# A change to a kernel

A Trainium2 kernel in raw Bass. Each change is traced through the code before it is run; then its result is given, and at the end why.

## The inputs

From the reference program:

~~~python
D_MODEL = 1024
BATCH = 1
SEQ = 512
DEPTH = 1
GRID_W = 64
CTX_LEN = 256
N_MIXERS = 4
EPS = 1e-6
N_MOD = 6
FNET_GROUPS = 4
FNET_GROUP_DIM = D_MODEL // FNET_GROUPS
NA_HEADS = 16
NA_HEAD_DIM = D_MODEL // NA_HEADS
NA_WIN_ROWS = 8
NA_WIN_COLS = 16
SG_CHUNK = 128
SG_GROUPS = 4
SG_DIM = D_MODEL
SG_GROUP_DIM = SG_DIM // SG_GROUPS
ATT_HEADS = 16
ATT_KV_HEADS = 4
ATT_GROUP = ATT_HEADS // ATT_KV_HEADS
ATT_HEAD_DIM = D_MODEL // ATT_HEADS
ATT_Q_BLOCK = 128
ROPE_THETA = 10000.0
FFN_DIM = 2816
FFN_CONV = 3
CONV_WIDTH = D_MODEL
CONV_K = 3
RET_HEADS = 4
RET_QK_DIM = D_MODEL // RET_HEADS
RET_V_DIM = 2 * RET_QK_DIM
RET_QK = RET_HEADS * RET_QK_DIM
RET_V = RET_HEADS * RET_V_DIM
CHUNK = 128
ROPE_BASE = 10000.0
D_FF = -(-8 * D_MODEL // (3 * 256)) * 256
IN_SIZES = (CONV_WIDTH, CONV_WIDTH, CONV_WIDTH, RET_QK, RET_QK, RET_V, RET_V, D_MODEL, D_MODEL)
N_IN = sum(IN_SIZES)
_drawn_inputs = setup_inputs
def setup_inputs(seed=0):
    out = dict(first_inputs(seed))
    for name, value in second_inputs(seed + 1).items():
        if name != "x":
            out[name + "_2"] = value
    return out
def setup_inputs(seed=0):
    import zlib
    import numpy as np
    out = dict(_drawn_inputs(seed))
    spreads = {}
    factors = {'b_mod': 3.503,
     'g_norm_mix': 8.0,
     'g_norm_ffn': 6.199,
     'b_ffn_conv': 21.598,
     'g_ret_2': 3.775}
    for name, (base, spread) in spreads.items():
        noise = np.random.default_rng([zlib.crc32(name.encode()), seed]).standard_normal(out[name].shape)
        drawn = base * np.exp(spread * noise) if base else spread * noise
        out[name] = jnp.asarray(drawn.astype(out[name].dtype))
    for name, factor in factors.items():
        out[name] = (out[name] * factor).astype(out[name].dtype)
    return out
~~~

## The kernel

This version passes the check below. Parts that the changes do not touch are left out, as marked.

~~~python
from contextlib import ExitStack
import numpy as np
import concourse.bass as bass
from concourse import mybir
P = 128
D = 1024
T = 512
KT = D // P
TT = T // P
FF = 2816
FT = FF // P
GROUP = 256
# ... lines 13 to 24 left out
PAIR = 2
# ... lines 26 to 53 left out
HALVES = [slice(i * HALF, (i + 1) * HALF) for i in range(2)]
# ... lines 55 to 79 left out
F1, F2, F3, F4, F5, F6, F7 = range(7)
QUARTER = QUAD * P
A1, A2 = slice(0, QUARTER), slice(QUARTER, 2 * QUARTER)
PRODUCTS = {"first": (F1, F5, F2, F6, F7, F3, F4), "later": (F1, F6, F7, F5, F2, F3, F4)}
HI = {"first": ("copy", F5, F7, F2, F1, F6, F3, F4), "later": ("copy", F1, F6, F7, F5, F2, F3, F4)}
LO_POOL = {"first": (F7, F2, F5, F1, F4), "later": (F1, F7, F2, F4)}
LO_DVE = {"first": ("add6", F6, "add3", F3), "later": ("add6", F6, F5, "add3", F3)}
JOINED = ("u", "vw", "c1", "c2")
DOWN_PAIRS = 4
STD_UNITS = {0: (0, 0, KT), 1: (0, KT, KT), 2: (0, 2 * KT, FT - 2 * KT), 3: (1, 2 * KT, FT - 2 * KT),
# ... lines 90 to 97 left out
def std_panel(f, u, s):
    return DN[f] + PAIR * list(STD_UNITS).index(u) + s
# ... lines 100 to 129 left out
def counted(order, p, what):
    first, later_ = order["first"], order["later"]
    if is_first(p):
        return LOADED + BASE[1] * len(later_) + first.index(what) + 1
    if p[0] == 1:
        return LOADED + BASE[1] * len(later_) + len(first) + (number(p) - 1) * len(later_) + later_.index(what) + 1
    extra = len(first) - len(later_) if p[0] == 4 else 0
    return LOADED + turn(p) * len(later_) + extra + later_.index(what) + 1
def down_joined(f, j, what):
    at = {"u": 1, "w": 2, "v": 3, "x": 4, "c1": 6, "c2": 8}
    return LOADED + (BASE[3 + f] + PAIR * (j - 1)) * len(JOINED) + at[what]
def t_at(f, what, k):
    return T_MADE[3 + f] + T_ORDER.index((what, k)) + 1
def joined_at(p, what):
    return LOADED + turn(p) * len(JOINED) + JOINED.index(what) + 1
# ... lines 145 to 157 left out
def build(nc, t, out):
# ... lines 159 to 163 left out
    with ctx:
# ... lines 165 to 178 left out
        tmp = sb("tmp", [P, 7, T])
# ... lines 180 to 186 left out
        gain_ffn, gain_12 = sb("gain_ffn", [P, KT]), sb("gain_12", [P, KT])
# ... lines 188 to 191 left out
        ps = ctx.enter_context(nc.psum_tensor("ps", [P, 8, T], F32))
# ... lines 193 to 207 left out
        forms_hi = {F1: w_hi[:, 0, A1], F6: w_hi[:, 0, A2], F4: w_hi[:, 1, A1], F3: w_hi[:, 1, A2],
                   F5: gates_r[:, 12, :], F2: gates_r[:, 14, :], F7: rope_r[:, 0, :]}
        forms_lo = {F1: w_lo[:, 0, A1], F6: w_lo[:, 0, A2], F4: w_lo[:, 1, A1], F3: w_lo[:, 1, A2],
                   F5: gates_r[:, 13, :], F2: gates_r[:, 15, :], F7: rope_r[:, 1, :]}
        mix_forms = {F5: S_F5, F2: S_F2, F7: S_F7}
# ... lines 213 to 234 left out
        T_AT = [{F7: 0, F4: 1, F6: 2}, {F7: 0, F6: 1, F4: 2}, {F7: 0, F4: 1, F6: 2}]
# ... lines 236 to 241 left out
        def moving(f, form, k):
# ... lines 243 to 245 left out
                return t1_of(f, k)
            b, t_ = {F1: (k, HALVES[0]), F5: (k, HALVES[1]), F2: (QUAD + k, HALVES[0]), F3: (QUAD + k, HALVES[1])}[form]
            return act_hi[:, b, t_], act_lo[:, b, t_]
        def product_out(form, o):
            bank, half = {F1: (1, 0), F6: (7, 0), F2: ((4, 2)[o], 0), F3: ((4, 2)[o], 1), F7: ((5, 3)[o], 0), F5: ((5, 3)[o], 1),
                          F4: ((5, 3)[o], 0)}[form]
            return ps[:, bank, HALVES[half]]
        in_gates, in_act = [t_view(gates_r, s) for s in (0, 6)], [t_view(w, 0) for w in (act_hi, act_lo)]
# ... lines 254 to 262 stand in the diff
            return ps[:, bank:bank + 2, :].rearrange("p s t -> p (s t)")[:, HALF:4 * HALF].rearrange("p (i t) -> p i t", i=3)
        def down_t1(k):
            return tmp[:, k % 4 // 2, HALVES[k % 2]]
        def down_rows(k):
            a = k // QUAD * KT + k % QUAD
            return a, a + QUAD
        def down_moving(form, p, k):
            c = p[2]
# ... lines 271 to 274 left out
            row, t_ = {F1: (a, HALVES[0]), F5: (a, HALVES[1]), F2: (b, HALVES[0]), F3: (b, HALVES[1])}[form]
            return wide_hi[:, row, t_], wide_lo[:, row, t_]
        def down_bank(j):
            return (4, 2)[j % 2]
        def down_out(form, p):
            bank = down_bank(p[1] + 1)
            b, half = {F1: (1, 0), F6: (7, 0), F7: (1, 1), F5: (7, 1), F2: (bank, 0), F3: (bank, 1), F4: (bank + 1, 0)}[form]
# ... lines 282 to 328 left out
        def mod_done(c, m):
            if c == 0:
                return KT + m + 1 - SHIFT_POOL
            q = MOD_ORDER.index(c)
# ... lines 333 to 366 left out
        mod_step, shift_product, shift_summed = (sem(n) for n in ("mod_step", "shift_product", "shift_summed"))
# ... lines 368 to 373 left out
        res_squared, squares_added, norm_summed, norm_std, norm_rstd = (
            [sem(f"{n}{i}") for i in range(4)]
            for n in ("res_squared", "squares_added", "norm_summed", "norm_std", "norm_rstd"))
# ... lines 377 to 384 left out
        form_lo_dve, joined, half_copied, gained = mod_early_loaded
        t_summed, t_hi_made = dft_loaded
        t_ready = sem("t_ready")
        dn_done, dn_free = [sem("dn_done0"), sem("dn_done1")], [sem("dn_free0"), sem("dn_free1")]
# ... lines 389 to 408 left out
        def _(sp):
# ... lines 410 to 414 left out
            def panel(p, slot, src, blocks):
# ... lines 416 to 421 left out
                dst = raw[:, slot, :].rearrange("p (k n) -> p k n", k=blocks)
# ... lines 423 to 428 left out
            def mod_chunk(c, slots=range(MOD_SLOTS)):
                for i in slots:
                    m = MOD_STEPS * i
                    if c != 1:
                        sp.wait_ge(mod_step, mod_done(MOD_ORDER[MOD_ORDER.index(c) - 1], m + MOD_STEPS - 1))
# ... lines 434 to 513 left out
            def pair_free(p, s):
                if s == 0:
                    sp.wait_ge(form_lo_dve, counted(LO_DVE, p, "add3"))
                sp.wait_ge(form_lo_pool, counted(LO_POOL, p, F4 if s else F2))
            def down_units(f, name):
                for u in range(UNITS):
                    n = STRASSEN_UNITS.index(u) if u in STRASSEN_UNITS else None
                    j, k0, blocks = STD_UNITS[u] if n is None else (1 + n // 2, n % 2 * KT, KT)
                    for s in range(PAIR):
                        last = u - 2
                        if u < 2:
                            pair_free(pair_of(f, FT - 2 + u), s)
                        elif last in STD_UNITS:
                            sp.wait_ge(split_done, std_panel(f, last, s) + 1)
                        else:
                            pair_free(pair_of(3 + f, STRASSEN_UNITS.index(last)), s)
                        slot = unit_slot(f, u) + s
                        m = PAIR * j + s
                        sp.dma_start(raw[:, slot, 0:blocks * P].rearrange("p (k n) -> p k n", k=blocks),
# ... lines 533 to 541 stand in the diff
            with sp.Fori(1, EIGHT // 2) as i:
                for u in range(2):
                    up_panels(i * 2 + u, u)
            seven_panels(0)
            down_units(0, "w_ffn_down")
            def w_in_tile(off, j):
                return w_in[:, :, off + j * P:off + (j + 1) * P]
            def mix_panels():
                tiles = [(off, j) for j in range(2) for off in (XC, GC, GB)] + [(GA, g) for g in range(EIGHT_GATES)]
# ... lines 551 to 622 left out
        def _(pool):
# ... lines 624 to 651 left out
            def fnet_add(n):
                t_ = FNET_TILES[n][1]
                pool.wait_ge(res_squared[0], n + 1)
                pool.wait_ge(squares_added[0], n - 1)
                nc.gpsimd.tensor_tensor(tmp[:, 0, t_], tmp[:, 0, t_], tmp[:, 1, t_], ADD).then_inc(squares_added[0], 1)
# ... lines 657 to 688 left out
            def add7(p):
# ... lines 690 to 692 left out
                if not opening(p):
                    pool.wait_ge(form_lo_pool, counted(LO_POOL, earlier(p), F7))
                nc.gpsimd.tensor_tensor(sum7(p), g[:, A1], v[:, A1], ADD).then_inc(form_summed, 1)
            def form_lo_of(form, p):
                g, v = raw_pair(p)
                if form in (F7, F5):
                    pool.wait_ge(form_summed, LOADED + turn(p) * 2 + (2 if form == F7 else 1))
                pool.wait_ge(form_hi_made, counted(HI, p, form))
                src = {F1: g[:, A1], F2: g[:, A2], F4: v[:, A2], F7: sum7(p), F5: sum5(p)}[form]
# ... lines 702 to 704 left out
            def pool_period(p, more=True):
                form_lo_of(F1, later(p))
                form_lo_of(F7, later(p))
                form_lo_of(F2, later(p))
# ... lines 709 to 718 left out
            def pool_first(pair0):
# ... lines 720 to 726 left out
                form_lo_of(F1, pair0)
                form_lo_of(F7, pair0)
                form_lo_of(F2, pair0)
# ... lines 730 to 742 left out
            def pool_down(f):
                unit = [pair_of(3 + f, n) for n in range(6)]
                def forms(n, more=None):
                    for form in (F1, F7, F2):
                        form_lo_of(form, unit[n])
                    if more is not None:
                        add5(unit[more])
                        add7(unit[more])
                    form_lo_of(F4, unit[n])
# ... lines 752 to 758 left out
                forms(0, 1)
                forms(1, 2)
                forms(2, 3)
                forms(3)
# ... lines 763 to 767 left out
                forms(4, 5)
                forms(5)
# ... lines 770 to 790 left out
            form_lo_of(F7, pair0)
            form_lo_of(F2, pair0)
            form_lo_of(F5, pair0)
            form_lo_of(F1, pair0)
# ... lines 795 to 806 left out
        def _(pe):
# ... lines 808 to 817 left out
            def tile(o, p, two, a_hi, a_lo, ready=None, k=KT, part=0, parts=1, again=False, between=None):
                if part == 0 and p is not None:
                    pe.wait_ge(split_done, p + 1)
                opens = p is not None and not (isinstance(p, int) and p == 0) and part == 0 and not again
                for b in range(k):
# ... lines 823 to 826 left out
                    if between and b == between[0]:
                        between[1]()
# ... lines 829 to 880 left out
            def half_sums(i, bank):
                n = FNET_FULL + FNET_HALF * (i + 1)
                pe.wait_ge(squares_added[0], FNET_FULL - 1 + (FNET_HALF - 1) * (i + 1))
# ... lines 884 to 898 left out
            def norm(n, banks, tokens=slice(0, T)):
                pe.wait_ge(squares_added[n], KT - 1)
# ... lines 901 to 934 left out
            def seven_up(f):
# ... lines 936 to 943 left out
                def bank_free(form, p):
                    first, second = is_first(p), isinstance(p[1], int) and p == (1, 0, 1)
                    if first and form in (F6, F2, F5):
                        pe.wait_ge(act_ready[2], {F6: 8, F2: 5, F5: 6}[form])
                    elif first and form == F1:
                        pe.wait_ge(squares_added[2], KT - 2)
                    elif begins(p) and f == 2 and form == F1:
# ... lines 951 to 953 left out
                    elif begins(p) and form == F1:
# ... lines 955 to 959 left out
                    elif form == F1 and not first:
                        pe.wait_ge(half_copied, LOADED + turn(p))
                    elif form == F6:
                        pe.wait_ge(joined, joined_at(earlier(p), "u"))
                    elif f == 2 and form in (F7, F2):
                        mix_bank_free(form, number(p))
                    elif form == F7 and second:
                        pe.wait_ge(norm_std[2], 1)
                    elif form == F7 and not first:
                        pe.wait_ge(wide_ready[f], number(earlier(p, 2)) + 1)
                    elif form == F2 and not second:
                        pe.wait_ge(conv_step[f], gate_free_at(earlier(p, 2)))
                    elif form == F4:
                        pe.wait_ge(joined, joined_at(p, "vw"))
                def mix_bank_free(form, n):
                    kind, j = MIX_PAIRS[n - 2] if n >= 2 else (None, None)
                    value = form == F7
# ... lines 977 to 990 left out
                def pair(p):
                    first = is_first(p)
                    t0 = T_MADE[1]
                    ready = {F1: (act_ready[2], 0), F5: (t_ready, t0), F2: (act_ready[2], QUAD), F3: (act_ready[2], QUAD),
                             F6: (t_ready, t0 + QUAD), F7: (t_ready, t0 + QUAD), F4: (t_ready, t0 + QUAD)}
                    for form in PRODUCTS["first" if first else "later"]:
# ... lines 997 to 999 left out
                        if first and form == F7:
# ... lines 1001 to 1015 left out
                    for b in range(2):
                        c0 = i * HALF + b * P
                        ins = mm(token_sum(i, b), tmp[:, s, c0:c0 + P], ones[:, 0:1], start=s == 0, stop=stop)
                return ins
            def spread(i):
                for o in ((ps[:, 2, 0:HALF], ps[:, 0, HALF:T]), (ps[:, 1, HALF:T], ps[:, 3, 0:HALF]))[i]:
                    for b in range(2):
                        pe.wait_ge(norm_rstd[3], 3 * i + 2 + b)
# ... lines 1024 to 1034 stand in the diff
                        o = out[:, t_] if halved and b == 0 else out
                        ins = product(o, *w_block(s, b), wide_hi[:, k0 + b, t_], wide_lo[:, k0 + b, t_],
                                      start and b == 0, stop and b == n - 1, opens=b == 0 and i == 0 and not again)
                    if between and b == between[0]:
                        between[1]()
                return ins
            def strassen_unit(f, p):
                j, c = p[1] + 1, p[2]
                last_up = pair_of(f, FT - 1)
                for form in PRODUCTS["later"]:
# ... lines 1045 to 1048 left out
                    if c == 0 and j == 1 and form in (F1, F6):
                        pe.wait_ge(t_ready, t_at(f, "lo", 5 if form == F1 else 4))
                    elif c == 0 and form in (F1, F6):
                        pe.wait_ge(joined, down_joined(f, j - 1, "v" if form == F1 else "x"))
                    elif c == 0 and form in (F2, F4) and j == 2:
                        pe.wait_ge(t_ready, t_at(f, "lo", 7))
                        pe.wait_ge(dn_free[f], 1 if form == F2 else 2)
                    elif c == 0 and form in (F2, F4) and j == 3:
                        pe.wait_ge(dn_free[f], 3 if form == F2 else 4)
                    begun = j == 1 and form in (F2, F3, F4)
                    more = j == 2 and form in (F2, F3, F4)
                    for k in range(QUAD):
                        if j == 1 and form in (F6, F7, F4):
# ... lines 1062 to 1065 left out
                        ins = product(down_out(form, p), form_hi(form, p)[:, sl], form_lo(form, p)[:, sl], *down_moving(form, p, k),
                                      c == 0 and k == 0 and form in (F1, F6, F2, F4) and not begun, c == 1 and k == QUAD - 1 and form in (F7, F5, F3, F4) and not more)
                    ins.then_inc(product_done, 1)
            def down_strassen(f):
                for u in range(3):
                    for s in range(PAIR):
# ... lines 1072 to 1076 left out
                        ins = std_tile(f, u, s, ps[:, 4 + s, :], start=u == 0, stop=u == 2)
                        if u == 2:
                            ins.then_inc(dn_done[f], 1)
                pe.wait_ge(t_ready, t_at(f, "lo", 2))
                for s in range(PAIR):
                    std_tile(f, 3, s, ps[:, 2 + s, :], stop=False).then_inc(part_done, 1)
                for n in range(4):
                    strassen_unit(f, pair_of(3 + f, n))
                for s in range(PAIR):
                    std_tile(f, 8, s, ps[:, 4 + s, :], start=False, halved=s == 1).then_inc(part_done, 1)
                for n in range(4, 6):
                    strassen_unit(f, pair_of(3 + f, n))
# ... lines 1089 to 1103 stand in the diff
                spread(1)
# ... lines 1105 to 1118 stand in the diff
                         (act_ready[1], 0) if u == 0 else None).then_inc(mix_done, 1)
                if j == 0:
                    norm(1, [2, 3])
            conv_tiles(0)
            conv_tiles(1)
            for g in range(EIGHT_GATES):
                if g < 2:
                    pe.wait_ge(mix_step, (1, 5)[g])
                elif g < 4:
# ... lines 1128 to 1136 left out
            pe.wait_ge(joined, joined_at(last, "u"))
# ... lines 1138 to 1247 left out
        def _(act):
# ... lines 1249 to 1323 left out
            do(lgt[:, 0, :], dec, ACT.Abs).then_inc(act_chain, 1)
            act.wait_ge(act_chain, TT + 1)
            do(lgt[:, 1, :], lgt[:, 0, :], ACT.Exp, scale=-1.0).then_inc(lg_exp, 1)
            def load_sqrt():
                do(small[:, 6, 0:1], eps[:, :], ACT.Sqrt)
            halves = HALVES
            def square(n, m, tokens=slice(0, T)):
                if m >= 2:
# ... lines 1332 to 1340 stand in the diff
                do(square, res[:, m, :], ACT.Square).then_inc(res_squared[1], 1)
            def gained_hi(n, m, gain):
                hi_of(act_hi[:, m, :], res[:, m, :], norm_hi_made[n], scale=gain)
            def std(n, dst, bank, tokens=slice(0, T), count=1):
                act.wait_ge(norm_summed[n], count)
                do(dst[:, tokens], ps[:, bank, tokens], ACT.Sqrt, scale=1.0 / D, bias=eps[:, :]).then_inc(norm_std[n], 1)
            def token_copies(f, k):
                if k:
                    act.wait_ge(t_ready, T_MADE[f] + (2 * k if f else k))
# ... lines 1350 to 1365 left out
            def form_hi_of(form, p):
                g, v = raw_pair(p)
                if p[0] >= 3 and number(p) in (0, 4) and form in (F1, F6):
                    act.wait_ge(part_done, part_at(p[0] - 3, 3 if number(p) else 1))
                elif p[0] >= 3 and number(p) in (0, 4) and form in (F4, F3):
                    act.wait_ge(part_done, part_at(p[0] - 3, 4 if number(p) else 2))
                elif p[0] >= 3 and number(p) == 0:
                    act.wait_ge(product_done, counted(PRODUCTS, pair_of(p[0] - 3, FT - 1), form))
                elif not opening(p):
                    act.wait_ge(product_done, counted(PRODUCTS, earlier(p), form))
                elif form in (F1, F6):
                    act.wait_ge(panel_used, SEVEN[p[0]] - 1)
                elif form in (F4, F3) and is_first(p):
                    act.wait_ge(wo_done, KT)
                elif form in (F4, F3) and p[0] == 2:
                    act.wait_ge(gate_done, EIGHT_GATES)
                elif form in (F4, F3):
                    act.wait_ge(up_done, PAIR * EIGHT)
                if form in (F1, F2):
                    raw_pair_loaded(act, p, 0)
                elif form == F4:
                    raw_pair_loaded(act, p, 1)
                elif form == F7:
                    act.wait_ge(form_summed, LOADED + turn(p) * 2 + 2)
                elif form == F5 and is_first(p):
                    act.wait_ge(form_summed, LOADED + turn(p) * 2 + 1)
                elif form in (F5, F6):
                    act.wait_ge(form_lo_dve, counted(LO_DVE, p, "add6"))
                else:
                    act.wait_ge(form_lo_dve, counted(LO_DVE, p, "add3"))
                src = {F1: g[:, A1], F2: g[:, A2], F4: v[:, A2], F7: sum7(p), F5: sum5(p) if is_first(p) else sum5_psum, F6: sum6_psum(p),
                       F3: sum5_psum}[form]
                hi_of(form_hi(form, p), src, form_hi_made)
            def sum_copy(p):
                act.wait_ge(form_summed, LOADED + turn(p) * 2 + 1)
                if is_first(p):
                    act.wait_ge(merge_ready, 5)
                elif begins(p) and p[0] == 2:
                    act.wait_ge(t_ready, T_MADE[2] + 2 * QUAD)
                elif begins(p) and p[0] >= 3:
                    act.wait_ge(t_ready, t_at(p[0] - 3, "lo", 5))
                elif begins(p):
                    act.wait_ge(conv_step[0], gate_free_at(pair_of(0, EIGHT - 2)))
                else:
                    act.wait_ge(form_lo_dve, counted(LO_DVE, earlier(p), F3))
                do(sum5_psum, sum5(p), ACT.Identity).then_inc(form_hi_made, 1)
            def half_copy(p):
                act.wait_ge(product_done, counted(PRODUCTS, p, F1))
                if begins(p):
                    act.wait_ge(t_ready, T_MADE[p[0]] + 2 * QUAD)
                elif not is_first(p):
                    act.wait_ge(joined, joined_at(earlier(p), "c1"))
                do(part_q1, product_out(F1, p[2]), ACT.Identity).then_inc(half_copied, 1)
            def seven_conv(p):
                j = number(p)
                act.wait_ge(joined, joined_at(p, "c1"))
# ... lines 1422 to 1430 left out
            def act_period(p, make=True):
                form_hi_of(F4, p)
                if make:
                    sum_copy(later(p))
                half_copy(p)
                if make:
                    form_hi_of(F1, later(p))
# ... lines 1438 to 1441 left out
                if make:
                    for form in (F6, F7, F5, F2, F3):
                        form_hi_of(form, later(p))
# ... lines 1445 to 1476 left out
            def ffn_gate():
# ... lines 1478 to 1485 left out
                sum_copy(pair0)
                for form in (F1, F6, F7, F5):
                    form_hi_of(form, pair0)
                eight_silu(EIGHT - 1)
                form_hi_of(F2, pair0)
                for k in range(QUAD):
                    token_hi_late(0, k)
                form_hi_of(F3, pair0)
                eight_wide(EIGHT - 1)
                form_hi_of(F4, pair0)
                sum_copy(later(pair0))
                half_copy(pair0)
                for form in (F1, F6, F7, F5, F2, F3):
                    form_hi_of(form, later(pair0))
# ... lines 1500 to 1502 left out
            def fnet_square(n):
# ... lines 1504 to 1506 left out
                if 2 <= n <= FNET_FULL:
                    act.wait_ge(squares_added[0], n - 1)
                elif n > FNET_FULL and (n - FNET_FULL) % FNET_HALF:
                    act.wait_ge(squares_added[0], n - 1 - i)
# ... lines 1511 to 1546 left out
            def down_copies(f, k):
                bank, (a, b) = DOWN_T_BANK[k], down_rows(k)
                if k < 3:
                    act.wait_ge(half_copied, LOADED + turn(pair_of(f, FT - 1)) + 1)
                    act.wait_ge(form_lo_dve, counted(LO_DVE, pair_of(f, FT - 1), F3))
                    act.wait_ge(joined, joined_at(pair_of(f, FT - 1), "u"))
# ... lines 1553 to 1555 left out
                if bank == 4:
                    act.wait_ge(dn_free[f], 2)
# ... lines 1558 to 1567 left out
            def down_half_copy(f, j):
                act.wait_ge(product_done, counted(PRODUCTS, (3 + f, j - 1, 1), F7))
                act.wait_ge(joined, joined_at(pair_of(f, FT - 1), "c1") if j == 1 else down_joined(f, j - 1, "c1"))
                do(part_q1, ps[:, 1, halves[0]], ACT.Identity).then_inc(half_copied, 2)
            def down_act(f, square=None):
                unit = [pair_of(3 + f, n) for n in range(6)]
                def forms(n, order=(F1, F6, F7, F5, F2, F3)):
                    for form in order:
                        form_hi_of(form, unit[n])
# ... lines 1577 to 1588 left out
                copies(4)
                made(2)
                late(0)
                made(3)
                late(1)
                copies(5)
                made(4)
                late(2)
                made(5)
# ... lines 1598 to 1616 stand in the diff
                down_half_copy(f, 1)
                forms(2, (F7, F5, F2, F3))
                if square:
                    square(0)
                    square(1)
                form_hi_of(F4, unit[2])
                sum_copy(unit[3])
                forms(3)
# ... lines 1625 to 1627 left out
                form_hi_of(F4, unit[3])
                down_half_copy(f, 2)
                sum_copy(unit[4])
                forms(4)
                form_hi_of(F4, unit[4])
                sum_copy(unit[5])
                forms(5)
                if square:
                    square(4)
                    square(5)
                    form_hi_of(F4, unit[5])
# ... lines 1639 to 1644 left out
                form_hi_of(F4, unit[5])
                act.wait_ge(product_done, counted(PRODUCTS, unit[4], F4))
                for m in range(3):
                    gained_hi(1, m, gain_12[:, m:m + 1])
                down_half_copy(f, 3)
                for m in range(3, 6):
                    if m > 3:
                        act.wait_ge(dn_free[0], m + 1)
                    gained_hi(1, m, gain_12[:, m:m + 1])
                square_both(4)
# ... lines 1655 to 1662 stand in the diff
                token_copies(2, k)
                token_hi(2, k)
                token_hi_late(2, k)
            act.wait_ge(norm_summed[1], 1)
            do(tmp[:, 4, :], ps[:, 3, :], ACT.Sqrt, scale=1.0 / D, bias=eps_squared[:, :]).then_inc(norm_std[1], 1)
            std(1, tmp[:, 6, :], 2)
            for j in range(2):
                xc, gc, gb = (ps[:, b, :] for b in CONV_BANK[j])
# ... lines 1671 to 1681 left out
            sum_copy(pair0)
            for form in (F1, F6, F7, F5, F2):
                form_hi_of(form, pair0)
            for g in range(EIGHT_GATES - 2, EIGHT_GATES):
                gate_sigmoid(g, ps[:, EIGHT_GATE_BANK[g], :])
            form_hi_of(F3, pair0)
# ... lines 1688 to 1736 left out
            def res_square(m):
                if m >= 2:
                    act.wait_ge(squares_added[2], m - 1)
# ... lines 1740 to 1742 left out
            for m in range(KT):
# ... lines 1744 to 1754 left out
                if m == QUAD:
                    sum_copy(pair0)
                    form_hi_of(F5, pair0)
                if m == KT - 3:
                    for form in (F7, F2, F1):
                        form_hi_of(form, pair0)
                if m == KT - 2:
                    form_hi_of(F6, pair0)
            res_square(KT - 1)
            half_copy(pair0)
            form_hi_of(F3, pair0)
            form_hi_of(F4, pair0)
            sum_copy(later(pair0))
            form_hi_of(F1, later(pair0))
            form_hi_of(F6, later(pair0))
            std(2, tmp[:, 4, :], 3)
            for form in (F7, F5, F2, F3):
                form_hi_of(form, later(pair0))
# ... lines 1773 to 1783 left out
            def last_square(n, m, tokens):
                if n >= 3:
                    act.wait_ge(squares_added[3], n - 2)
                do(tmp[:, 0 if n == 0 else 1 if n % 2 else 4, tokens], res[:, m, tokens], ACT.Square).then_inc(res_squared[3], 1)
            def square_row(m):
                act.wait_ge(dn_free[1], m + 1)
# ... lines 1790 to 1796 left out
            for m in (6, 7):
                act.wait_ge(dn_free[1], m + 3)
                last_square(m, m, halves[0])
            out_gain(6, 0)
            act.wait_ge(dn_free[1], 11)
            last_square(8, 6, halves[1])
            token_std(0)
            act.wait_ge(dn_free[1], 12)
# ... lines 1805 to 1812 left out
        def _(dve):
# ... lines 1814 to 1836 left out
            def mod_tile(c, m):
# ... lines 1838 to 1840 left out
                else:
# ... lines 1842 to 1844 left out
                    dve.wait_ge(modw_loaded[m // MOD_STEPS], 16 * (MOD_ORDER.index(c) + 1))
# ... lines 1846 to 1914 left out
            def add_squares(m):
                square, gained_square = square_slots(m)
                dve.wait_ge(res_squared[1], m + 1)
                tt(tmp[:, 1, :], tmp[:, 1, :], gained_square, ADD)
                tt(tmp[:, 0, :], tmp[:, 0, :], square, ADD).then_inc(squares_added[1], 1)
                dve.wait_ge(squares_added[1], m)
            def gained_lo(n, m, gain):
                dve.wait_ge(norm_hi_made[n], m + 1)
                stt(out=act_lo[:, m, :], in0=res[:, m, :], scalar=gain, in1=f32(act_hi[:, m, :]), op0=MUL, op1=SUB
                    ).then_inc(act_ready[n], 1)
# ... lines 1925 to 1933 left out
            def fnet_add(n):
# ... lines 1935 to 1937 left out
                tt(tmp[:, 0, t_], tmp[:, 0, t_], tmp[:, 1, t_], ADD).then_inc(squares_added[0], 1)
                dve.wait_ge(squares_added[0], n - i)
# ... lines 1940 to 1968 left out
            def add3(p):
                dve.wait_ge(form_lo_dve, counted(LO_DVE, p, "add3") - 1)
                tt(sum5_psum, sum6_psum(p), raw_pair(p)[0][:, A2], ADD).then_inc(form_lo_dve, 1)
# ... lines 1972 to 1975 left out
            def join(what, p):
                o = p[2]
                if what == "u":
                    dve.wait_ge(product_done, counted(PRODUCTS, p, F6))
                    dve.wait_ge(half_copied, LOADED + turn(p) + 1)
                    if not opening(p):
                        dve.wait_ge(joined, joined_at(earlier(p), "vw"))
                    ins = tt(part_u, part_q1, product_out(F6, o), SUB)
                elif what == "vw":
                    dve.wait_ge(product_done, counted(PRODUCTS, p, F7 if is_first(p) else F5))
                    if not opening(p):
                        dve.wait_ge(joined, joined_at(earlier(p), "c2"))
                    dve.wait_ge(joined, joined_at(p, "u"))
                    u = part_u.rearrange("p (o t) -> p o t", o=1).broadcast_to([P, 2, HALF])
                    ins = tt(parts_vw, u, value_psum(o).rearrange("p (i t) -> p i t", i=2), SUB)
                elif what == "c1":
                    dve.wait_ge(product_done, counted(PRODUCTS, p, F3))
                    dve.wait_ge(joined, joined_at(p, "vw"))
# ... lines 1994 to 1999 left out
                ins.then_inc(joined, 1)
            def seven_gate(p):
                dve.wait_ge(joined, joined_at(p, "c1"))
# ... lines 2003 to 2011 left out
            def seven_value(p):
                b = value_psum(p[2])
                dve.wait_ge(joined, joined_at(p, "c2"))
                tt(b, b, tmp[:, 4, :], MUL).then_inc(conv_step[1], 1)
            def seven_product(p):
# ... lines 2017 to 2020 left out
                else:
                    dve.wait_ge(joined, joined_at(p, "c2"))
# ... lines 2023 to 2027 left out
            def dve_period(p, make=True, behind=False):
                join("c2", earlier(p))
# ... lines 2030 to 2049 left out
                if make:
                    form_lo_dve_of(F5, later(p))
                    add3(later(p))
# ... lines 2053 to 2083 left out
            def mix_early(n):
                (kind, j), p = MIX_PAIRS[n], pair_of(2, n)
                c1, c2 = gate_psum(p[2]), value_psum(p[2])
                done, more = (joined, joined_at(p, "c1")), (joined, joined_at(p, "c2"))
                if kind == "value":
                    conv_value(j, c1, done)
                    conv_value(j + 1, c2, more)
                elif kind == "gate":
                    gate_scale(j, c1, done)
                    gate_scale(j + 1, c2, more)
                else:
                    conv_start(j if kind == "first" else j + 1, c1, c2, done, more)
            def mix_late(n):
                (kind, j), p = MIX_PAIRS[n], pair_of(2, n)
                c1, c2 = gate_psum(p[2]), value_psum(p[2])
                if kind == "value":
                    conv_lo(j, c1)
                    conv_lo(j + 1, c2)
                elif kind != "gate":
                    conv_taps(j if kind == "first" else j + 1, c2)
            def dve_last(p):
                join("c2", p)
# ... lines 2106 to 2132 left out
            def ffn_product():
# ... lines 2134 to 2166 left out
                add3(pair0)
# ... lines 2168 to 2177 left out
                add3(later(pair0))
# ... lines 2179 to 2231 left out
            def down_join(f, what, j):
# ... lines 2233 to 2236 left out
                if what == "u":
                    dve.wait_ge(product_done, counted(PRODUCTS, p, F5))
                    dve.wait_ge(half_copied, LOADED + BASE[3 + f] + PAIR * j)
                    dve.wait_ge(joined, joined_at(pair_of(f, FT - 1), "c2") if j == 1 else down_joined(f, j - 1, "c2"))
                    tt(part_u, part_q1, q6, SUB).then_inc(joined, 1)
                elif what == "w":
                    dve.wait_ge(joined, down_joined(f, j, "u"))
                    tt(part_w, part_u, r5, SUB).then_inc(joined, 1)
                elif what == "v":
                    dve.wait_ge(joined, down_joined(f, j, "w"))
                    tt(part_u, r7, part_u, SUB).then_inc(joined, 1)
                elif what == "x":
                    dve.wait_ge(joined, down_joined(f, j, "v"))
                    tt(part_v, part_u, r5, ADD).then_inc(joined, 1)
                elif what == "c1":
# ... lines 2252 to 2254 left out
                    dve.wait_ge(joined, down_joined(f, j, "x"))
                    tt(ps[:, bank, :], ps[:, bank, :], parts_q1w, ADD).then_inc(joined, 2)
                else:
# ... lines 2258 to 2260 left out
                    dve.wait_ge(joined, down_joined(f, j, "c1"))
                    t_ = slice(0, T) if j < 3 else halves[0]
                    tt(ps[:, bank + 1, t_], ps[:, bank + 1, t_], tmp[:, 2, t_], ADD).then_inc(joined, 2)
            def down_dve(f, residual, add=None, late_mod=None, decays=None):
# ... lines 2265 to 2268 left out
                def finish(j, s):
                    down_join(f, ("c1", "c2")[s], j)
                    dve.wait_ge(joined, down_joined(f, j, ("c1", "c2")[s]))
                    residual(PAIR * j + s)
                def lo(form, n):
                    form_lo_dve_of(form, unit[n])
                down_parts(f, 0)
                down_t_sums(f, 0)
                for k in range(1, 6):
# ... lines 2278 to 2282 left out
                    if late_mod and k == 3:
                        late_mod(0)
                        late_mod(1)
                for m in range(2):
                    dve.wait_ge(dn_done[f], m + 1)
                    residual(m)
                down_lo(f, 5)
                down_late(f, 3)
# ... lines 2291 to 2325 stand in the diff
                add6(unit[3])
                lo(F6, 3)
                lo(F5, 3)
                add3(unit[3])
                lo(F3, 3)
                if add:
                    add(2)
                    add(3)
                if late_mod:
                    late_mod(4)
                    late_mod(5)
# ... lines 2337 to 2339 left out
                finish(2, 0)
                lo(F6, 4)
                lo(F5, 4)
                add3(unit[4])
                finish(2, 1)
                lo(F3, 4)
                if late_mod:
                    late_mod(6)
                    late_mod(7)
# ... lines 2349 to 2351 left out
                add3(unit[5])
                lo(F3, 5)
                if add:
                    add(4)
                    add(5)
                    join_parts(3)
                    finish(3, 0)
                    finish(3, 1)
# ... lines 2360 to 2379 stand in the diff
                dve.wait_ge(modw_loaded[m % 2], 16 * (len(MOD_ORDER) - 1 + m // 2 + 1))
                for (sl, kept), start, dst in zip(silu_kept, (mod_bias(5)[:, m:m + 1], partial), (partial, mod[:, 5 * KT + m:5 * KT + m + 1])):
                    ins = nc.vector.tensor_tensor_reduce(out=w[:, sl], in0=w[:, sl], in1=kept, scale=1.0, scalar=start,
                                                         op0=MUL, op1=ADD, accum_out=dst)
                    if dst is partial:
                        link(ins)
                ins.then_inc(mod_step, 1)
            def decays():
                link(tt(gain_12[:, :], late_cols("g_final", KT), late_cols("g_mix_2", KT), MUL))
# ... lines 2389 to 2401 left out
            def scaled_row(m, source, tokens=slice(0, T)):
                return stt(out=res[:, m, tokens], in0=source, scalar=mod[:, 5 * KT + m:5 * KT + m + 1], in1=res[:, m, tokens], op0=MUL, op1=ADD)
            def mod_residual(m):
                dve.wait_ge(mod_step, mod_done(5, m))
                if m == KT - 1:
                    scaled_row(m, part_v, halves[1])
                t_ = slice(0, T) if m < KT - 1 else halves[0]
                scaled_row(m, ps[:, down_bank(m // PAIR) + m % PAIR, t_], t_).then_inc(dn_free[0], 1)
# ... lines 2410 to 2416 stand in the diff
                token_sums(2, k)
                token_lo(2, k)
                token_lo_late(2, k)
            scale = tmp[:, 4, :]
            rstd(1, scale)
            dve.wait_ge(norm_rstd[1], 2)
            for j in range(2):
                xc, gc, gb = (ps[:, b, :] for b in CONV_BANK[j])
# ... lines 2425 to 2438 left out
            add3(pair0)
# ... lines 2440 to 2447 left out
            add3(later(pair0))
# ... lines 2449 to 2454 left out
            join("c2", last)
# ... lines 2456 to 2597 left out
            for m in range(KT):
# ... lines 2599 to 2605 left out
                if m == KT - 1:
                    add3(pair_of(1, 0))
                if m:
                    dve.wait_ge(res_squared[2], m + 1)
                    tt(tmp[:, 0, :], square_psum if m < KT - 1 else tmp[:, 1, :], tmp[:, 0, :], ADD).then_inc(squares_added[2], 1)
                    dve.wait_ge(squares_added[2], m)
# ... lines 2612 to 2623 left out
            add3(later(pair0))
# ... lines 2625 to 2636 left out
            def down_residual(m):
# ... lines 2638 to 2640 left out
                tt(res[:, m, t_], ps[:, down_bank(m // PAIR) + m % PAIR, t_], res[:, m, t_], ADD).then_inc(dn_free[1], 1)
            def last_added(n, tokens=slice(0, T)):
                if n:
                    dve.wait_ge(res_squared[3], n + 1)
                    tt(tmp[:, 0, tokens], tmp[:, 0, tokens], tmp[:, 1 if n % 2 else 4, tokens], ADD).then_inc(squares_added[3], 1)
                    dve.wait_ge(squares_added[3], n)
            down_dve(1, down_residual, last_added)
            def half_residual(i, s):
                m, t_ = KT - PAIR + s, halves[i]
                dve.wait_ge(dn_done[1], PAIR + PAIR * i + s + 1)
                dve.wait_ge(dn_free[1], m + 1)
                tt(res[:, m, t_], ps[:, 4 + PAIR * i + s, t_], res[:, m, t_], ADD).then_inc(dn_free[1], 1)
# ... lines 2653 to 2701 left out
~~~

## The check

Each version is built for the chip and then run in the instruction-level simulator with its race detector on. The run must end, and the outputs must be finite and agree with the reference within bounds. A version can fail by a data race, a semaphore race, a deadlock, NaN or inf, wrong values, a read of memory that it has not written, or a refusal by the build. The simulator fills memory that was never written with NaN and refuses most reads of bytes that still belong to an earlier tile.

## Change 1, to the kernel above

~~~diff
--- before.py
+++ after.py
@@ -254,9 +254,9 @@
         down_t = [[in_act, in_gates], [in_gates, in_act]]
         mod_rows = [mod_early[:, 3, :], mod_early[:, 7, :]]
         def square_slots(m):
-            if 0 < m < 6:
+            if 0 < m < 4:
                 return [mod_rows[m % 2][:, i * T:(i + 1) * T] for i in range(2)]
-            s = {0: 0, 6: 2, 7: 5}[m]
+            s = {0: 0, 4: 2, 5: 5, 6: 2, 7: 5}[m]
             return tmp[:, s, :], tmp[:, s + 1, :]
         def down_sums(k):
             bank = DOWN_T_BANK[k]
@@ -533,9 +533,9 @@
                                      view(t[name], FT)[:, k0:k0 + blocks, m * P:(m + 1) * P]).then_inc(raw_loaded[slot], 16)
                     if f == 0 and u == 1:
                         sp.wait_ge(product_done, counted(PRODUCTS, pair_of(0, FT - 1), F4))
-                    if f == 0 and u in (1, 2, 7, 9):
+                    if f == 0 and u in (1, 5, 7, 9):
                         for i in range(2):
-                            row = 2 * (1, 2, 7, 9).index(u) + i
+                            row = 2 * (1, 5, 7, 9).index(u) + i
                             if row >= 2:
                                 sp.wait_ge(mod_step, mod_done(5, row - 2))
                             sp.dma_start(mod_rows[i], w_mod[:, 5, row, :]).then_inc(modw_loaded[i], 16)
@@ -1024,11 +1024,11 @@
                         ins = mm(o[:, b * P:(b + 1) * P], ones[:, :], diagonals[i][b], start=True, stop=True)
                     ins.then_inc(norm_summed[3], 1)
             def std_tile(f, u, s, out, tokens=slice(0, T), start=True, stop=True, again=False, between=None,
-                         halved=False):
+                         halved=False, blocks=None):
                 j, k0, n = STD_UNITS[u]
                 p = std_panel(f, u, s)
                 pe.wait_ge(split_done, p + 1)
-                for b in range(n):
+                for b in blocks or range(n):
                     if j == 0:
                         pe.wait_ge(wide_ready[f], k0 + b + 1)
                     for i, t_ in enumerate(halves if halved and b == 0 else [tokens]):
@@ -1089,15 +1089,16 @@
             def down_end():
                 f = 1
                 pe.wait_ge(dn_free[f], 6)
-                for s in range(PAIR):
-                    std_tile(f, 11, s, ps[:, 4 + s, halves[0]], halves[0]).then_inc(dn_done[f], 1)
+                std_tile(f, 11, 0, ps[:, 4, halves[0]], halves[0]).then_inc(dn_done[f], 1)
+                std_tile(f, 11, 0, ps[:, 6, halves[1]], halves[1], again=True, blocks=range(3))
+                std_tile(f, 11, 1, ps[:, 5, halves[0]], halves[0]).then_inc(dn_done[f], 1)
                 pe.wait_ge(joined, down_joined(f, 3, "x"))
                 def first_sums():
                     pe.wait_ge(dn_free[f], 10)
                     pe.wait_ge(squares_added[3], 7)
                     token_sums(0, [(0, 8, True)]).then_inc(norm_summed[3], 1)
-                std_tile(f, 11, 0, ps[:, 6, halves[1]], halves[1], again=True).then_inc(dn_done[f], 1)
-                std_tile(f, 11, 1, ps[:, 7, halves[1]], halves[1], again=True, between=(1, first_sums)).then_inc(dn_done[f], 1)
+                std_tile(f, 11, 0, ps[:, 6, halves[1]], halves[1], again=True, blocks=range(3, 6)).then_inc(dn_done[f], 1)
+                std_tile(f, 11, 1, ps[:, 7, halves[1]], halves[1], again=True, between=(4, first_sums)).then_inc(dn_done[f], 1)
                 token_sums(1, [(0, 8, False), (4, 9, False)])
                 spread(0)
                 token_sums(1, [(1, 10, True)]).then_inc(norm_summed[3], 1)
@@ -1105,14 +1106,16 @@
             ffn_up()
             seven_up(0)
             down_strassen(0)
-            pe.wait_ge(dn_free[0], 6)
+            pe.wait_ge(joined, down_joined(0, 3, "x"))
             for s in range(PAIR):
-                std_tile(0, 11, s, ps[:, 4 + s, :]).then_inc(dn_done[0], 1)
+                std_tile(0, 11, s, ps[:, 6 + s, :]).then_inc(dn_done[0], 1)
             def conv_tiles(j):
                 for s in range(3):
                     u = 3 * j + s
-                    if j == 0:
-                        pe.wait_ge(*((dn_free[0], 9 + s) if s < 2 else (joined, down_joined(0, 3, "x"))))
+                    if 2 <= u < 4:
+                        pe.wait_ge(dn_free[0], 9 + u - 2)
+                    elif u < 2:
+                        pe.wait_ge(dn_free[0], 5 + u)
                     if j == 1 and s == 1:
                         pe.wait_ge(norm_std[1], 2)
                     tile(ps[:, CONV_BANK[j][s], :], MIX + u, u % 2, act_hi, act_lo,
@@ -1332,9 +1335,9 @@
                     act.wait_ge(squares_added[n], m - 1)
                 do(tmp[:, 0 if m == 0 else 1, tokens], res[:, m, tokens], ACT.Square).then_inc(res_squared[n], 1)
             def square_both(m):
-                if 3 <= m < 6:
+                if m == 3 or m >= 6:
                     act.wait_ge(squares_added[1], m - 2)
-                elif m >= 6:
+                elif m >= 4:
                     act.wait_ge(joined, down_joined(0, 3, "c2"))
                 square, gained_square = square_slots(m)
                 do(gained_square, res[:, m, :], ACT.Square, scale=col("g_final", m))
@@ -1598,19 +1601,20 @@
                 late(3)
                 copies(6)
                 sum_copy(unit[0])
-                forms(0, (F1, F6))
+                forms(0, (F1, F6, F7, F5, F2))
                 made(6)
                 late(4)
-                forms(0, (F7, F5, F2))
                 copies(7)
-                forms(0, (F3,))
+                forms(0, (F3, F4))
+                sum_copy(unit[1])
+                forms(1, (F1,))
                 made(7)
                 late(5)
-                form_hi_of(F4, unit[0])
-                sum_copy(unit[1])
+                forms(1, (F6, F7, F5))
                 late(6)
+                forms(1, (F2,))
                 late(7)
-                forms(1)
+                forms(1, (F3,))
                 form_hi_of(F4, unit[1])
                 sum_copy(unit[2])
                 forms(2, (F1, F6))
@@ -1655,8 +1659,9 @@
                 square_both(5)
                 for m in (6, 7):
                     act.wait_ge(dn_free[0], m + 3)
-                    act.wait_ge(squares_added[1], 5)
+                    act.wait_ge(squares_added[1], 3)
                     gained_hi(1, m, gain_12[:, m:m + 1])
+                for m in (6, 7):
                     square_both(m)
             down_act(0)
             for k in range(2):
@@ -2291,35 +2296,34 @@
                 dve.wait_ge(t_ready, t_at(f, "lo", 5))
                 add6(unit[0])
                 down_parts(f, 6)
+                lo(F6, 0)
                 down_t_sums(f, 6)
-                lo(F6, 0)
+                lo(F5, 0)
+                add3(unit[0])
                 down_lo(f, 6)
                 down_late(f, 4)
-                lo(F5, 0)
-                add3(unit[0])
+                lo(F3, 0)
                 down_parts(f, 7)
-                lo(F3, 0)
                 down_t_sums(f, 7)
                 add6(unit[1])
                 down_lo(f, 7)
+                lo(F6, 1)
                 down_late(f, 5)
+                lo(F5, 1)
+                add3(unit[1])
                 down_late(f, 6)
                 down_late(f, 7)
-                lo(F6, 1)
-                lo(F5, 1)
-                add3(unit[1])
                 lo(F3, 1)
-                if late_mod:
-                    late_mod(2)
-                    late_mod(3)
                 add6(unit[2])
                 lo(F6, 2)
                 lo(F5, 2)
                 join_parts(1)
                 add3(unit[2])
-                finish(1, 0)
                 lo(F3, 2)
-                finish(1, 1)
+                for s in range(PAIR):
+                    if late_mod:
+                        late_mod(2 + s)
+                    finish(1, s)
                 if add:
                     add(0)
                     add(1)
@@ -2360,20 +2364,19 @@
                     return
                 for m in range(1, 4):
                     add_squares(m)
+                for m in range(2):
+                    gained_lo(1, m, gain_12[:, m:m + 1])
                 join_parts(3)
-                gained_lo(1, 0, gain_12[:, 0:1])
-                finish(3, 0)
-                finish(3, 1)
-                for m in range(1, 6):
+                gained_lo(1, 2, gain_12[:, 2:3])
+                for s in range(PAIR):
+                    finish(3, s)
+                    gained_lo(1, 3 + s, gain_12[:, 3 + s:4 + s])
+                gained_lo(1, 5, gain_12[:, 5:6])
+                for m in (6, 7):
+                    half_row(m)
                     gained_lo(1, m, gain_12[:, m:m + 1])
-                add_squares(4)
-                half_row(6)
-                add_squares(5)
-                gained_lo(1, 6, gain_12[:, 6:7])
-                half_row(7)
-                gained_lo(1, 7, gain_12[:, 7:8])
-                add_squares(6)
-                add_squares(7)
+                for m in range(4, KT):
+                    add_squares(m)
             def late_mod(m):
                 w, partial = mod_rows[m % 2], small[:, m // TT, m % TT:m % TT + 1]
                 dve.wait_ge(silu_row_copied, 3)
@@ -2410,7 +2413,7 @@
             def half_row(m):
                 dve.wait_ge(dn_done[0], m - 3)
                 dve.wait_ge(dn_free[0], m + 1)
-                scaled_row(m, ps[:, m - 2, :]).then_inc(dn_free[0], 1)
+                scaled_row(m, ps[:, m, :]).then_inc(dn_free[0], 1)
             down_dve(0, mod_residual, late_mod=late_mod, decays=decays)
             for k in range(2):
                 token_parts(2, k)
~~~

### Trace

1. The hunks in order:
- `square_slots`: rows 4 and 5 move from `mod_rows` to `tmp` slots 2,3 and 5,6. Rows 6 and 7 keep those slots.
- SP: the second pair of late `w_mod` rows is loaded at u=5, not u=2.
- `std_tile`: gains `blocks`.
- `down_end`: blocks 0-2 of the bank 6 half 1 tile go ahead of the wait on joined "x"; `between` is (4, ...).
- PE tail for f=0: unit 11 goes to banks 6,7 after "x"; the conv waits become `dn_free[0]` 5, 6, 9, 10.
- `square_both`: waits rearranged.
- `down_act`: forms of units 0 and 1 interleaved differently with made/late.
- ACT tail: `squares_added[1]` wait 5 becomes 3; squares 6 and 7 follow both gains.
- DVE: lo/add3 moved, `late_mod(2)` and `late_mod(3)` beside `finish(1, s)`, tail reordered.
- `half_row`: reads bank m.

2. SP rows. Rows 2 and 3 load at the end of u=5, after `mod_done(5, 0)` and `mod_done(5, 1)`, which DVE reaches at k==3. `late_mod(2)` follows `lo(F3, 2)`, whose raw panels are unit 6, loaded after u=5. Row 4 at u=7 waits on `late_mod(2)`, which needs nothing from u=8. `mod_residual(2)` follows `late_mod(2)`, and `mod_residual(3)` follows `late_mod(3)`. The k-th wait on `modw_loaded` still meets the k-th load. No cycle is visible.

3. `std_tile` with blocks. n = 22-16 = 6. `range(3)` gives start at b=0 and no stop; `range(3,6)` gives no start and stop at b=5. Does another start in bank 6 clear the bits in between? The tile put between them goes to bank 5, so the sum survives. Bank 7 half 1 still waits on "x", the join that reads F5 at (7,1). Bank 6 is named by no `down_out` entry. Whether bank 6 holds one of the 512-wide form sums rests on unprinted definitions; PE would have issued unit 5's F3 product before this point, and that product needs both forms of F3. No fault is shown.

4. Do the ACT and DVE form orders still match the counts? ACT for unit 0: copy, F1, F6, F7, F5, F2, F3, F4. Unit 1: copy, F1, F6, F7, F5, F2, F3, F4. That is `HI["later"]`. DVE: add6, F6, F5, add3, F3 twice, which is `LO_DVE["later"]`. The made/late sequence (made 6, late 4, made 7, late 5, 6, 7) is unchanged on ACT, and so is its DVE counterpart.

5. Can the earlier F6 of unit 1 on ACT deadlock before `late(6)`? It waits for product F6 of unit 0. Unit 0 has c=0, and `down_rows` gives c=0 to k=0..3, so it needs only late 0..3, made earlier. `sum_copy(unit[1])` waits for `lo(F3, 0)`, and DVE reaches that after `down_lo(6)` and `down_late(4)`, both fed by ACT beforehand. `down_parts(7)` now follows `lo(F3, 0)`; whether `copies(7)` waits on it is in lines left out, so nothing is concluded from it.

6. Tail progress for f=0. DVE runs `add_squares` 1..3, gained_lo 0 and 1, joins, gained_lo 2, `finish(3,0)`, gained_lo 3, `finish(3,1)`, gained_lo 4 and 5, `half_row(6)`. `dn_free[0]` is 6 before, 8 after the finishes, 9 and 10 after the half rows. ACT's gained_hi 4 and 5 wait for 5 and 6, both met. gained_hi 6 waits for 9 and squares 3, met. gained_hi 7 precedes `square_both(6)`, which waits for 4, and `add_squares(4)` follows gained_lo 7. There is no cycle. Slot reuse: row 6 reuses slots 2,3 after `add_squares(4)` (count 4), row 7 reuses 5,6 after count 5. Those two reuses are closed.

7. The first use of slots 2,3 now belongs to row 4. What does DVE still read in `tmp[:, 2, :]`? In `down_join`, "c2" runs
`tt(ps[:, bank + 1, t_], ps[:, bank + 1, t_], tmp[:, 2, t_], ADD).then_inc(joined, 2)`
with `t_` the full row for j<3 and `halves[0]` for j=3. The other half is handled by `mod_residual(7)`: `scaled_row(m, part_v, halves[1])`. `down_out` puts F4 at (bank+1, 0) and nothing at (bank+1, 1), so for j<3 the upper half of `tmp[:, 2, :]` must supply the "x" result, which "x" writes only to `part_v`. Hence `part_v` is `tmp[:, 2, 256:512]`.

8. Order of that read. `finish(3, 1)` issues c2, which raises `joined` to `down_joined(0, 3, "c2")`, then waits on it, then calls `mod_residual(7)`. The read of `part_v` therefore starts after the c2 increment. It is covered first by the next instruction's `dn_free[0]` increment, to 8.

9. ACT side. After gained_hi 5 (`dn_free[0]` >= 6) comes `square_both(4)`. The new branch is `elif m >= 4: act.wait_ge(joined, down_joined(0, 3, "c2"))`. It then writes `gained_square` into `tmp[:, 3, :]` and `square` into `tmp[:, 2, :]`, 512 columns wide. Does any wait imply `dn_free[0]` >= 8? The last one was 6, `joined` stops at c2, and `down_half_copy(f, 3)` is earlier still. The dn_free wait for 9 stands after `square_both(5)`. In the old code slots 2,3 were first written by row 6, behind `act.wait_ge(dn_free[0], m + 3)` = 9, so the read was covered; moving row 4 there loses the cover.

10. Could the engines order this by themselves? The Trainium skill's architecture overview says each engine has its own instruction stream and synchronizes only through semaphores. The write of slot 2 on ACT and the read of `part_v` on DVE share one gate, the c2 increment, and neither waits for the other. A write-after-read pair on SBUF is left open. A large delay in ACT could keep values right, but the race detector judges order.

11. Remaining: `half_row` banks 6,7 match the PE writes after "x". Conv u=0,1 wait for 5 and 6, fitting banks 4,5, and u=2,3 wait for 9 and 10; `CONV_BANK` is left out, so that match is unproved. gained_hi 6 with count 3 agrees with `mod_rows` being last used by row 3.

12. Forecast: the orders and counts hold and no cycle appears, but the square of row 4 on ACT may overwrite `part_v` while DVE's row 7 residual reads it, with nothing ordering the two. This should be reported as a data race.

Verdict before the run: it fails with a data race (chance of passing: 9 in 100).

### Result

The version failed with a data race.

~~~text
RaceCondition: Single-core race (core 0)
READ(tmp) without proper synchronization with prior op WRITE(tmp) which is Activation instruction #413, but this READ is only synchronized with Activation instructions through #409.
Prior Instruction I-9543 : ACT Activation out=[dt.float32@tmp_set+1024:[[3584, 128], [1, 512]]] in=[dt.float32@res_set+2048:[[4096, 128], [1, 512]], 0, 1, 0] func=ActivationFunctionType.Square  update:S[res_squared1]++1
Current Instruction I-11886 : DVE TensorScalarPtr wait:S[mod_step]>=44 out=[dt.float32@res_set+3840:[[4096, 128], [1, 256]]] in=[dt.float32@tmp_set+1280:[[3584, 128], [1, 256]], dt.float32@mod_set+47:[[48, 128], [1, 1]], dt.float32@res_set+3840:[[4096, 128], [1, 256]]] op0=AluOpType.mult reverse0=False op1=AluOpType.add reverse1=False apply_transpose=False is_tensor_scalar_addr=False is_scalar_tensor_tensor=True is_tensor_tensor_scan=False negate_second_output=False 
~~~

## Trying a fix

Steps 7 to 9 found it. The prior WRITE at `tmp_set+1024` is the square of row 4; the DVE READ at `tmp_set+1280`, 256 columns of it, is `scaled_row(m, part_v, halves[1])` for row 7. The "c2" gate precedes that read; the repair must wait for `dn_free[0]` at 8.

~~~diff
--- before.py
+++ after.py
@@ -1339,5 +1339,5 @@
                     act.wait_ge(squares_added[1], m - 2)
                 elif m >= 4:
-                    act.wait_ge(joined, down_joined(0, 3, "c2"))
+                    act.wait_ge(dn_free[0], KT)
                 square, gained_square = square_slots(m)
                 do(gained_square, res[:, m, :], ACT.Square, scale=col("g_final", m))
~~~

Count 8 comes from the last instruction of `mod_residual(7)`, issued after both "c2" and the `part_v` read, so it covers every access the old wait covered and that read too. DVE reaches it needing only `gained_hi` 0 to 3, which ACT issues before `square_both(4)`, so no cycle forms. Left risk: the first fault may hide another in the moved forms, in slots 5 and 6, or in the conv banks, whose definitions are not printed. Chance of passing: 82 in 100.

The patched version passed the check.

The run confirms that waiting for `dn_free[0]` at `KT` passes the check; the patched version was not run on a chip. The patch cures the fault. It adds little order beyond what the read needs: the `part_v` read carries no increment, so the wait also covers the next instruction of `mod_residual(7)`. It gives up overlap: the square of row 4 may no longer run beside the row 7 residual. "needing only `gained_hi` 0 to 3" is false: DVE also needs squares 0 to 3, through `dve.wait_ge(res_squared[1], m + 1)`, the copy of `down_half_copy(f, 3)`, through the wait on `half_copied` in join "u", and PE's products.

## Why change 1 failed

The deciding rule is that two engines are ordered only through semaphores, as the Trainium skill's architecture overview has it, so an increment does not cover what its engine does after it. Before the change, row 6 was the first to square into these slots, behind the wait for `dn_free[0]` at 9. DVE's queue is strict FIFO by the Trainium skill's page on PSUM, so a later DVE increment covers the read. A chip would be exposed too: an early square would replace values that the row 7 residual still needs.

The trace in hindsight. The forecast was right, by the real cause. Steps 7 to 10 decided it, and they hold: the placement of `part_v`, its read issued after the c2 increment, and ACT's gates ending at 6 and c2. The offsets in the message confirm the placement that step 7 inferred without a printed definition. In step 5, "it needs only late 0..3" is too narrow: in unit 0 PE's F1 and F6 products also wait for `t_at(f, "lo", 5)` and `t_at(f, "lo", 4)`. DVE issues `down_lo(f, 5)` before any form of unit 0, so the conclusion does not change. Step 5 left the gate of `copies(7)` open, step 3 the placement of the F3 sums, and step 11 `CONV_BANK`; all rested on left-out lines. The patched version keeps those orders and clears the check, so none showed as a fault under it. What step 8 says of the increment of `dn_free[0]` to 8 is what the repair uses.

To carry over. When a scratch slot is reused earlier than before, list every remaining reader of its old contents on another engine, and check that some wait at or before the new write, on the writer's engine, is met only by an increment ordered at or after the last such read, directly or through other engines. An increment issued just before that read does not cover it.
